# A change to a kernel

A Trainium2 kernel in raw Bass. Each change is traced through the code before it is run; then its result is given, and at the end why.

## The inputs

From the reference program:

~~~python
D_MODEL = 1024
BATCH = 1
SEQ = 256
DEPTH = 2
HEAD_DIM = 64
N_MOBA_HEADS = D_MODEL // (2 * HEAD_DIM)
N_DSA_HEADS = D_MODEL // (2 * HEAD_DIM)
MOBA_WIDTH = N_MOBA_HEADS * HEAD_DIM
DSA_WIDTH = N_DSA_HEADS * HEAD_DIM
MIX_WIDTH = MOBA_WIDTH + DSA_WIDTH
ROPE_THETA = 500000.0
ROPE_DIM = HEAD_DIM // 4
MOBA_BLOCK = 256
MOBA_TOPK = 3
MOBA_Q_CHUNK = 32
N_IDX_HEADS = 8
IDX_DIM = 64
DSA_TOPK = 256
DSA_Q_CHUNK = 64
D_FF = 2816
CONV_WIDTH = 3
NORM_EPS = 1e-6
N_MOD = 6
PROJ_WIDTH = 3 * MOBA_WIDTH + 3 * DSA_WIDTH + N_IDX_HEADS * IDX_DIM + IDX_DIM + N_IDX_HEADS
D_MIX = D_MODEL
S5_WIDTH = D_MIX // 2
S5_GROUP_CH = 16
S5_GROUPS = S5_WIDTH // S5_GROUP_CH
S5_STATE = 64
S5_CHUNK = 128
GLA_WIDTH = D_MIX - S5_WIDTH
GLA_HEADS = 4
GLA_DK = GLA_WIDTH // 2
GLA_HEAD_K = GLA_DK // GLA_HEADS
GLA_HEAD_V = GLA_WIDTH // GLA_HEADS
GLA_GATE_RANK = 16
GLA_GATE_TAU = 16.0
GLA_CHUNK = 64
IN_COLS = S5_WIDTH + 2 * GLA_DK + 2 * GLA_WIDTH + GLA_GATE_RANK
N_EXPERTS = 8
def setup_inputs(seed=0):
    out = dict(first_inputs(seed))
    for name, value in second_inputs(seed + 1).items():
        if name != "x":
            out[name + "_2"] = value
    return out
def setup_inputs(seed=0):
    import zlib
    import numpy as np
    out = dict(_drawn_inputs(seed))
    spreads = {}
    factors = {'g_post_mix': 3.225,
     'g_pre_ffn': 2.961,
     'b_conv': 3.409,
     'g_post_ffn': 4.053,
     'mod_b_2': 3.206,
     's5_lam_re_2': 64.0,
     's5_lam_im_2': 33.832,
     's5_log_dt_2': 35.912,
     's5_b_re_2': 35.408,
     's5_b_im_2': 54.616,
     's5_c_re_2': 43.696,
     's5_c_im_2': 38.544,
     's5_b_glu_2': 64.0,
     'gla_b_alpha_2': 8.0,
     'gla_head_gain_2': 5.808,
     'ln_mix_b_2': 2.721,
     'moe_b_router_2': 5.621,
     'ln_ffn_b_2': 2.839}
    for name, (base, spread) in spreads.items():
        noise = np.random.default_rng([zlib.crc32(name.encode()), seed]).standard_normal(out[name].shape)
        drawn = base * np.exp(spread * noise) if base else spread * noise
        out[name] = jnp.asarray(drawn.astype(out[name].dtype))
    for name, factor in factors.items():
        out[name] = (out[name] * factor).astype(out[name].dtype)
    return out
~~~

## The kernel

This version passes the check below. Parts that the changes do not touch are left out, as marked.

~~~python
import math
import numpy as np
import concourse.bass as bass
from concourse import mybir
F32 = mybir.dt.float32
F32R = mybir.dt.float32r
U8 = mybir.dt.uint8
ALU = mybir.AluOpType
ACT = mybir.ActivationFunctionType
AX = mybir.AxisListType
P = 128
D = 1024
S = 256
NT = S // P
KD = D // P
# ... lines 16 to 24 left out
NE = 8
CW = 256
# ... lines 27 to 33 left out
SLOT = KD * CW
NEG = -1e30
LOWEST = -3e38
TSPAN = 32
# ... lines 38 to 43 stand in the diff
GROUPS = FF[3] // MW
CAP = P
EXTRA = 2 * S // (CAP + 1)
TURNS = NE + EXTRA
# ... lines 48 to 54 left out
STEP = {what: j for j, what in enumerate(TURN)}
# ... lines 56 to 60 left out
def by_pool(j):
    return TURN[j][0] == "down" and TURN[j][2] == 1
# ... lines 63 to 68 left out
LN_FFN = 88
# ... lines 70 to 73 left out
def constants():
# ... lines 75 to 78 left out
    key = np.arange(S)
    query = p[:, None] + P * np.arange(NT)[None, :]
    causal = np.where(key[None, None, :] <= query[:, :, None], 0.0, NEG).astype(np.float32)
    levels = np.zeros((P, len(LEVELS), P), np.float32)
# ... lines 83 to 104 left out
        self.count, self.at, self.owner = {}, {}, {}
    def of(self, engine):
        return Done(self, engine)
    def until(self, *event):
        return self.sems[event[0]], self.known[event]
# ... lines 110 to 113 left out
class Done:
# ... lines 115 to 117 left out
        self.before = dict(self.signals.count)
    def end(self, *names):
        for n in names:
            self.signals.at["each", n] = self.signals.count[n] - self.before.get(n, 0)
# ... lines 122 to 125 left out
        s.at[event] = s.count[name]
# ... lines 127 to 134 left out
        s.at[event] = s.count[name]
# ... lines 136 to 146 left out
    return ("pe_tile", "up", l, 0, 2 * g + 1) if key[4] else ("pe_used", "up", l, g)
# ... lines 148 to 199 left out
def program(nc, A, out, sems, known):
    sig = Signals(sems, known)
    until, within = sig.until, sig.within
    sb = lambda name, cols, dt=F32: nc.alloc_sbuf_tensor(name, [P, cols], dt)[:, :]
    parts = {}
    def sb_split(name, cols):
        t = sb(name, cols)
        parts[name] = nc.alloc_sbuf_tensor_at(name + "_part", [P, cols], F32R, offset=nc.sbuf_base - 4 * cols)
        return t
    def split(ap):
        return bass.AP(parts[ap.tensor.name], ap.offset, ap.ap)
    def whole(ap):
        return split(ap).bitcast(F32)
    plan = chunk_plan()
    where = {key: i for i, (key, _) in enumerate(plan)}
    x = sb("x", NT * D).rearrange("p (t d) -> p t d", t=NT)
    xn = sb_split("xn", NT * D).rearrange("p (t d) -> p t d", t=NT)
    hT = sb_split("hT", KD * S).rearrange("p (k s) -> p k s", k=KD)
    ring = sb_split("ring", SLOTS * SLOT)
    mod_gate = sb("mod_gate", 3 * D).rearrange("p (m d) -> p m d", m=3)
    mod_col = sb("mod_col", 2 * 48).rearrange("p (b c) -> p b c", b=2)
    fused = sb("fused", 2 * KD).rearrange("p (b c) -> p b c", b=2)
    scale_col = sb("scale_col", 2 * KD).rearrange("p (b c) -> p b c", b=2)
    mod_acc = sb("mod_acc", CW)
    gate_pick = sb("gate_pick", 4 * P).rearrange("p (b c) -> p b c", b=4)
# ... lines 225 to 232 stand in the diff
    sin = sb("sin_sb", NT * 8).rearrange("p (t f) -> p t f", t=NT)
    levels = sb("levels_sb", len(LEVELS) * P, U8).rearrange("p (n i) -> p n i", n=len(LEVELS))
    parity = sb("parity_sb", P)
    before = sb("before_sb", NE * NE).rearrange("p (a b) -> p a b", a=NE)
    ones = sb("ones", P)
    prow = sb_split("prow", 6 * P).rearrange("p (n c) -> p n c", n=6)
    pcol = sb("pcol", 6 * P).rearrange("p (n c) -> p n c", n=6)
    crow = gate_pick[:, 0, :]
    dt_row = sb("dt_row", 4).rearrange("p (l g) -> p l g", l=2)
    c_act = sb("c_act", 2 * KD).rearrange("p (b k) -> p b k", b=2)
    s5p = sb("s5p", 2 * 5 * 16).rearrange("p (l v j) -> p l v j", l=2, v=5)
    s5t = sb("s5t", 12 * 16).rearrange("p (v j) -> p v j", v=12)
# ... lines 245 to 252 left out
    class Carve:
        def __init__(self, at=0):
            self.at = at
        def __call__(self, pattern, **sizes):
            n = math.prod(sizes.values())
            v = region[:, self.at:self.at + n]
            self.at += n
            assert self.at <= REGION, self.at
            names = " ".join(sizes)
            return v.rearrange(f"p ({names}) -> p {names}", **dict(list(sizes.items())[:-1])) if len(sizes) > 1 else v
    c1 = Carve()
    proj = c1("", t=NT, n=PROJ1)
    qk = c1("", b=4, c=4, s=S)
    kiT = c1("", s=S)
    kidup = c1("", t=NT, n=P)
    idx_r = c1("", b=2, s=512)
# ... lines 269 to 283 stand in the diff
    uT = c2("", c=4, s=S)
    gqT = c2("", c=2, s=S)
    gkT = c2("", c=2, s=S)
    aT = c2("", s=S)
# ... lines 288 to 290 left out
    work_at = c2.at
# ... lines 292 to 304 left out
    w_hi = [low("", n=SLOT), low("", n=SLOT), high("", n=SLOT), high("", n=SLOT)]
    hf_hi = [prow.rearrange("p n c -> p (n c)")[:, i * S:(i + 1) * S] for i in range(2)] + [low("", s=S), low("", s=S)]
    assert low.at <= work_at and high.at <= REGION
    hT_hi = xn.rearrange("p t d -> p (t d)").rearrange("p (k s) -> p k s", k=KD)
# ... lines 309 to 328 left out
    moe_hT_hi = cm("", b=2, n=MW)
    moe_y = cm("", n=D)
    place = cm("", t=NT, n=TURNS + 1)
    weight = cm("", t=NT, n=TURNS + 1)
# ... lines 333 to 338 stand in the diff
    def slot(key):
        i = where[key] % SLOTS
        return ring[:, i * SLOT:(i + 1) * SLOT]
    def loaded(key, r=None):
        i = where[key]
        n = 16 * (i // SLOTS + 1)
        return sems[f"slot_loaded{i % SLOTS}"], n if r is None else r * (16 * CHUNKS // SLOTS) + n
    def col(l, name, n=1, at=0):
        r = (PROW if l < 2 else PROW2)[name] + at
# ... lines 348 to 354 left out
    def source(key, turn=None):
# ... lines 356 to 375 left out
        if kind == "up":
# ... lines 377 to 380 left out
            return w[:, g * CW:(g + 1) * CW].rearrange("(k p) n -> p k n", p=P), KD, CW
        w = A["w_down"][li] if l < 2 else A["ffn_w_down_2"][0]
        return w[g * CW:(g + 1) * CW, :].rearrange("(k p) n -> p k n", p=P), 2, D
    def chunk(key):
        _, k, n = source(key)
        return slot(key)[:, 0:k * n].rearrange("p (k n) -> p k n", k=k)
    def hi_part(key):
# ... lines 388 to 393 stand in the diff
        return moe_hi[where[key] % SLOTS].rearrange("p (k n) -> p k n", k=k), chunk(key)
    def y_ready(l, stage, t):
        if t == 0:
# ... lines 397 to 406 left out
    with nc.Block() as block:
        @block.tensor
        def _(pe):
# ... lines 410 to 413 left out
            def bank(key, freed, among=None):
                among = among or usable[0]
                b = among[turn[0] % len(among)]
                turn[0] += 1
                if user[b]:
                    pe.wait_ge(*until(*user[b]))
                user[b] = freed
                bank_of[key] = b
                return psum[b]
# ... lines 423 to 426 left out
                m.then_inc(*done("pe_tile", *key))
# ... lines 428 to 432 left out
            def ada_sum(l, part, q, first):
                key = ("ada", l, q)
                pe.wait_ge(*loaded(key))
# ... lines 436 to 446 left out
                m.then_inc(*done("pe_tile", "columns", l, part))
# ... lines 448 to 452 left out
                m.then_inc(*done("pe_tile", "gate", l, h))
# ... lines 454 to 473 left out
                            m.then_inc(*done("pe_tile", "norm", l, stage, b))
                        elif b == 3:
                            m.then_inc(*done("norm_turned", l, stage))
            def hT_ready(l, stage):
                pe.wait_ge(*until("hT", l, stage, 2))
                pe.wait_ge(*until("hTd", l, stage, 3))
            def first_projections(l):
# ... lines 481 to 489 left out
                        m.then_inc(*done("pe_tile", "norm_t", l, t, b))
                def hT_half(t):
                    pe.wait_ge(*until("hT", l, "t", t, 2))
                    pe.wait_ge(*until("hTd", l, "t", t, 3))
                def half(i, t):
                    n, o = first[i]
                    key = ("in", l, n)
                    pe.wait_ge(*loaded(key))
# ... lines 498 to 502 left out
                        m.then_inc(*done("pe_tile", *key))
# ... lines 504 to 511 left out
            def in_tokens(l, n, among=None):
                key = ("in", l, n)
                pe.wait_ge(*loaded(key))
                w = chunk(key)
                nn = w.shape[2]
                o = bank(key, ("in_out", l, n), among).rearrange("p (t n) -> p t n", t=NT)
                for t in range(NT):
# ... lines 519 to 524 stand in the diff
                pe.wait_ge(*loaded(key))
                w = chunk(key)
                nn = w.shape[2]
                o = bank(key, ("in_out", l, n), among).rearrange("p (t n) -> p t n", t=NT)
                for i in range(-(-nn // P)):
                    r = min(P, nn - i * P)
                    for k in range(KD):
                        m = nc.tensor.matmul(o[0:r, i, :], w[:, k, i * P:i * P + r], hT[:, k, :],
                                             start=k == 0, stop=k == KD - 1)
                m.then_inc(*done("pe_tile", *key))
# ... lines 535 to 554 left out
                        m.then_inc(*done("pe_tile", "idx", l, t, n))
            def attention(l):
# ... lines 557 to 560 left out
                for u in range(len(UNITS1) + 2):
# ... lines 562 to 576 left out
                        m.then_inc(*done("pe_tile", "sc", l, u))
# ... lines 578 to 590 left out
                    if u >= 2:
# ... lines 592 to 600 left out
                        pe.wait_ge(*until("att_pT", l, u - 2))
                        for i, h in enumerate(heads):
                            for kb in range(t + 1):
                                at = (i * (t + 1) + kb) * P
# ... lines 605 to 607 left out
                        m.then_inc(*done("pe_tile", "pv", l, u - 2))
# ... lines 609 to 614 left out
            def out_projection(l):
# ... lines 616 to 625 left out
                for n in range(2):
                    pe.wait_ge(*loaded(("out", l, n)))
                    part(n, (0, 1)).then_inc(*done("pe_used", "out", l, n))
                pe.wait_ge(*loaded(("out", l, 2)))
                part(2, (0,))
                pe.wait_ge(*loaded(("out", l, 3)))
# ... lines 632 to 634 left out
            def product(o, a_hi, a_lo, b_hi, b_lo, start, stop):
                nc.tensor.matmul(o, split(a_hi), split(b_hi), start=start, stop=False, skip_group_check=True)
                nc.tensor.matmul(o, split(a_lo), split(b_hi), start=False, stop=False, skip_group_check=True)
                return nc.tensor.matmul(o, split(a_hi), split(b_lo), start=False, stop=stop, skip_group_check=True)
            def ffn(l):
                tiles = [None] * 4
                up_banks = range(3)
                def up(g):
                    keys = [("up", l, 0, g, m) for m in (0, 1)]
                    for i in range(2):
                        o = bank(("up", l, 0, 2 * g + i), ("up_out", l, 0, 2 * g + i), up_banks)
                        for m, key in enumerate(keys):
                            if i == 0:
                                pe.wait_ge(*until("w_lo", *key))
                            w, wh = chunk(key), hi_part(key)
                            for k in range(KD):
                                sl = slice(i * P, (i + 1) * P)
                                if (g, m, i, k % 2) == (0, 0, 0, 0):
                                    pe.wait_ge(*until("hT_lo", l, k // 2))
# ... lines 654 to 656 left out
                                last.then_inc(*done("pe_tile", "up", l, 0, 2 * g + i))
                            elif i == 1:
                                last.then_inc(*done("pe_used", "up", l, g))
                def down_part(f, t):
                    key = ("down", l, 0, f // 2)
                    w, wh = chunk(key), hi_part(key)
                    pe.wait_ge(*until("up_out", l, 0, f))
                    ts = slice(t * P, (t + 1) * P)
# ... lines 665 to 708 left out
            def mixer_two(l):
                norm_tiles(l, "mix")
# ... lines 711 to 721 left out
                def alpha_low():
                    o = bank(("lg", l), ("gla_z", l), (7,))
                    pe.wait_ge(*until("w_alpha", l))
                    pe.wait_ge(*until("in_out", l, 8))
# ... lines 726 to 728 left out
                    m.then_inc(*done("pe_tile", "lg", l))
# ... lines 730 to 737 left out
                        m.then_inc(*done("pe_tile", "bu", l, u, r))
# ... lines 739 to 756 left out
                    m.then_inc(*done("pe_tile", "s5o", l, u))
                pe.wait_ge(*until("bst", l, 1))
                pe.wait_ge(*until("in_out", l, 0))
                for u in range(10):
                    if u == 4:
                        pe.wait_ge(*until("in_out", l, 1))
# ... lines 763 to 780 left out
                pe.wait_ge(*loaded(key))
# ... lines 782 to 789 left out
                    m.then_inc(*done("pe_tile", "glu", l, b))
# ... lines 791 to 802 left out
                            m.then_inc(*done("pe_tile", "off", l, par))
                for n, half in enumerate(LEVELS):
# ... lines 805 to 807 left out
                    for t in range(NT):
                        for c in range(2):
                            for par in range(2):
                                r = 64 * par
                                at = c * S + t * P
# ... lines 813 to 816 left out
                                    m.then_inc(*done("pe_tile", "lv", l, n, par))
                pe.wait_ge(*until("off_out", l, 1))
                pe.wait_ge(*until("lv_out", l, len(LEVELS) - 1, 1))
                pe.wait_ge(*until("in_out", l, 5))
# ... lines 821 to 827 left out
                    m.then_inc(*done("pe_tile", "go", l, t))
# ... lines 829 to 835 left out
            def mixture():
# ... lines 837 to 852 left out
                def body(e, r):
                    now = (lambda *ev: until(*ev, e)) if r is None else (lambda *ev: within(r, 0, *ev, e))
                    for j, (what, g, a) in enumerate(TURN):
                        if j == 0:
                            pe.wait_ge(*(until("moe_xg_lo", "start") if r is None else within(r, 1, "moe_xg_lo", e)))
                        if what == "gate" and a == 0:
                            if g >= 2:
                                pe.wait_ge(*now("moe_h", g - 2))
                            elif r is not None:
                                pe.wait_ge(*within(r, 1, "moe_h", GROUPS - 1 - g, e))
                        if what == "down" and a == 0:
# ... lines 864 to 870 stand in the diff
                                hs = slice((2 * a + i) * P, (2 * a + i + 1) * P)
                                for c in range(2):
                                    cs = slice(c * 512, (c + 1) * 512)
                                    last = product(y_b[c], moe_hT_hi[:, g % 2, hs], moe_hT[:, g % 2, hs], wh[:, i, cs], w[:, i, cs],
                                                   g + a + i == 0, g == GROUPS - 1 and a + i == 2)
                        else:
                            o = up_b[2 * (g % 2) + (what == "up")]
                            for i in range(KD // 2):
                                k = a * (KD // 2) + i
                                last = product(o, xg_hi[:, k, :], xg[:, k, :], wh[:, i, :], w[:, i, :], k == 0, k == KD - 1)
                        last.then_inc(*done("moe_used", j, e))
                        if j in TURNED:
                            f = TURNED[j]
                            pe.wait_ge(*now("moe_h", f))
# ... lines 885 to 887 left out
                        if j in Z_AT and r is not None:
                            i = Z_AT[j]
                            pe.wait_ge(*(now("moe_added", i - 1) if i else now("moe_y", 1)))
                            spread_y(i, "moe_z", i, e)
                        if j == SPREAD_AT:
                            if r is not None:
                                pe.wait_ge(*now("moe_added", 3))
# ... lines 895 to 909 left out
                m.then_inc(*done("pe_tile", "places"))
# ... lines 911 to 927 left out
                             start=True, stop=True).then_inc(*done("pe_tile", "cT"))
# ... lines 929 to 937 left out
            norm_tiles(0, "mix")
# ... lines 939 to 941 left out
            for l in range(LAYERS):
                if l < 2:
                    if l == 0:
                        hT_ready(l, "mix")
                        ada_bank(0, 1, 7)
# ... lines 947 to 953 stand in the diff
                                ada_sum(0, 1, q, 8)
                        if i == 4:
                            indexer(l)
# ... lines 957 to 985 left out
                    m.then_inc(*done("pe_tile", "router"))
# ... lines 987 to 990 left out
        def _(sp):
            sp.dma_start(ident, A["const_ident"]).then_inc(*sig_sp.dma("ident_loaded"))
            sp.dma_start(crow[0:KD, :], A["c"][0].rearrange("(k p) -> k p", p=P)).then_inc(*sig_sp.dma("c_rows", 0))
            sp.dma_start(gate_pick[0:KD, 1, :], A["c_2"][0].rearrange("(k p) -> k p", p=P)).then_inc(*sig_sp.dma("c_rows", 1))
            body = where["moe", 3, "loop", 0]
            for i, (key, _) in enumerate(plan[:body]):
# ... lines 997 to 999 left out
                sp.dma_start(chunk(key), src).then_inc(sems[f"slot_loaded{i % SLOTS}"], 16)
            sp.wait_ge(*until("turns"))
            n = sp.value_load(turns[0:1, 0:1], min_val=NE - 1, max_val=TURNS - 1)
            with sp.Fori(0, n) as r:
                turn = sp.value_load(turns[0:1, bass.ds(r + 1, 1)], min_val=0, max_val=NE - 1)
                for c in range(CHUNKS):
# ... lines 1006 to 1009 left out
                    sp.dma_start(chunk(key), src).then_inc(sems[f"slot_loaded{(body + c) % SLOTS}"], 16)
# ... lines 1011 to 1017 left out
        def _(pool):
# ... lines 1019 to 1022 left out
            def table_start(l):
                nc.gpsimd.tensor_copy(eC[:, :, 0:1], s5p[:, l - 2, 1, :].unsqueeze(2)).then_inc(*done("pool_chain", l, "c0"))
                nc.gpsimd.tensor_copy(eS[:, :, 0:1], s5p[:, l - 2, 2, :].unsqueeze(2)).then_inc(*done("pool_chain", l, "s0"))
            def table_step(l, k, h0):
# ... lines 1027 to 1038 left out
                nc.gpsimd.tensor_tensor(oc, oc, ta, ALU.subtract).then_inc(*done("pool_chain", l, k, h0, 4))
                nc.gpsimd.tensor_tensor(os_, os_, tb, ALU.add).then_inc(*done("pool_chain", l, k, h0, 5))
            TABLE_STEPS = [(1 << i, h0) for i in range(8) for h0 in range(0, 1 << i, TSPAN)]
            def ffn(l):
                if l:
                    pool.wait_ge(*until(*y_free(l, "mix", 3)))
                    if l == 1:
                        pool.wait_ge(*until("s5_params"))
# ... lines 1047 to 1059 left out
                    nc.gpsimd.memset(stat[:, 63:64], 0.0).then_inc(*done("tables", l + 1))
            def mixture():
                def body(e, r):
                    for j in range(CHUNKS):
# ... lines 1064 to 1077 stand in the diff
                g, h = g5[:, u % 2], h5[:, u % 2]
                pool.wait_ge(*until("s5_g", l, u))
                if u == 0:
                    pool.wait_ge(*until("cst", l))
                if u >= 2:
                    pool.wait_ge(*until("pe_tile", "s5o", l, u - 2))
# ... lines 1084 to 1088 left out
                nc.gpsimd.tensor_tensor(h[:, 0], h[:, 0], p5[:, 0], ALU.subtract).then_inc(*done("pool_chain", l, "r", u, 4))
# ... lines 1090 to 1109 left out
                    pool.wait_ge(*(until("pe_tile", "norm", nl, nstage, 3) if t else until("norm_turned", nl, nstage)))
# ... lines 1111 to 1113 left out
            def powers(l, stage):
                nl, nstage = (l, "ffn") if stage == "mix" else (l + 1, "mix")
                for t in range(NT):
                    power(stat[:, 42 + t:43 + t], l, "post", stage, t)
                    if nl < 2:
# ... lines 1119 to 1126 stand in the diff
                    for u in range(8):
                        if u not in DVE_UNITS:
                            rotate(l, u)
                    pool.wait_ge(*until("s5_y", l, 1))
# ... lines 1131 to 1148 left out
        def _(act):
            done = sig_act
            def tile(*key):
                act.wait_ge(*until("pe_tile", *key))
                return psum[bank_of[key]]
            def run(out_, in_, func, *event, **kw):
                return nc.scalar.activation(out_, in_, func, **kw).then_inc(*done(*event))
# ... lines 1156 to 1164 left out
            def norm_out(l, stage):
                act.wait_ge(*until("scales", l, stage))
                scale, shift = modulation(l, stage)
                for b in (0, 2):
                    p_ = tile("norm", l, stage, b)
                    for i in range(2):
                        k = 2 * b + i
                        name = ("hT", l, stage, b) if i else ("hT_half", l, stage, b)
                        run(hT[:, k, :], p_[:, i * S:(i + 1) * S], ACT.Identity, *name,
                            scale=scale[:, k:k + 1], bias=shift[:, k:k + 1])
            def norm_halves(l):
                act.wait_ge(*until("scales", l, "mix"))
                scale, shift = modulation(l, "mix")
                for t in range(NT):
                    for b in (0, 2):
                        act.wait_ge(*until("pe_tile", "norm_t", l, t, b))
                        p_ = psum[bank_of["norm", l, "mix", b]]
                        for i in range(2):
                            k = 2 * b + i
                            name = ("hT", l, "t", t, b) if i else ("hT_half", l, "mix", t, b)
                            run(hT[:, k, t * P:(t + 1) * P], p_[:, i * S + t * P:i * S + t * P + P], ACT.Identity, *name,
                                scale=scale[:, k:k + 1], bias=shift[:, k:k + 1])
            def norm_split(l):
                act.wait_ge(*until("scales", l, "ffn"))
                scale, shift = modulation(l, "ffn")
                def high_part(b):
                    run(split(hT_hi[:, 2 * b:2 * b + 2, :]), hT[:, 2 * b:2 * b + 2, :], ACT.Copy, "hT_hi", l, b)
                for b in (0, 2):
                    p_ = tile("norm", l, "ffn", b)
                    for i in range(2):
                        k = 2 * b + i
                        run(hT[:, k, :], p_[:, i * S:(i + 1) * S], ACT.Identity, "hT_half", l, "ffn", b, i,
                            scale=scale[:, k:k + 1], bias=shift[:, k:k + 1])
                    act.wait_ge(*done.prev())
                    high_part(b)
                    act.wait_ge(*until("hTd", l, "ffn", b + 1))
                    high_part(b + 1)
            def in_out(l, n):
                p_ = tile("in", l, n).rearrange("p (t n) -> p t n", t=NT)
                nn = min(CW, PROJ1 - n * CW)
                run(proj[:, :, n * CW:n * CW + nn], p_[:, :, 0:nn], ACT.Copy, "in_out", l, n)
            def post_squares(l, stage, t):
                act.wait_ge(*until(*y_ready(l, stage, t)))
                act.wait_ge(*done.prev())
                for c in range(2):
                    i = 2 * t + c
                    if c:
# ... lines 1212 to 1231 stand in the diff
                    norm_halves(l)
                else:
                    norm_out(l, "mix")
                if l == 0:
                    later_constants()
# ... lines 1237 to 1245 stand in the diff
                            run(qk[:, 0, 2 * j:2 * j + 2, :].rearrange("p c s -> p (c s)"), p_, ACT.Copy, "qk_out", l, "qi", j)
                        p_ = tile("kiT", l)
                        run(kiT, p_[:, 0:S], ACT.Copy, "kiT_out", l)
# ... lines 1249 to 1257 left out
                for b, name in ((1, "mq"), (2, "mk")):
                    for j in range(2):
                        p_ = tile("qk", l, b, name, j)
                        run(qk[:, b, 2 * j:2 * j + 2, :].rearrange("p c s -> p (c s)"), p_, ACT.Copy, "qk_out", l, name, j,
                            scale=0.125 if b == 1 else 1.0)
                for u, (g, t, n) in enumerate(UNITS1):
                    if g == 1 and (t, n) == (0, 0):
                        for b, name in ((0, "dq"), (3, "dk")):
                            for j in range(2):
                                p_ = tile("qk", l, b, name, j)
                                run(qk[:, b, 2 * j:2 * j + 2, :].rearrange("p c s -> p (c s)"), p_, ACT.Copy, "qk_out", l, name, j,
                                    scale=0.125 if b == 0 else 1.0)
                    act.wait_ge(*until("att_max", l, u))
                    if u >= 2:
                        act.wait_ge(*until("pe_tile", "pT", l, u - 2))
# ... lines 1273 to 1353 left out
            def mixture():
                def leading_part(e, r, j):
                    key = ("moe", 3, e, j)
                    act.wait_ge(*loaded(key, r))
# ... lines 1358 to 1362 left out
                    hi, w = moe_parts(e, j)
                    run(split(hi), w, ACT.Copy, "moe_hi", j, e)
                def picked(e, r):
                    for b in range(2):
                        act.wait_ge(*(until("moe_picked", b, e) if r is None else within(r, 0, "moe_picked", b, e)))
                        for i in range(4):
                            k = 4 * b + i
                            run(xg[:, k, :], psum[2 + b][:, i * CAP:(i + 1) * CAP], ACT.Identity, "moe_xg", k, e,
                                scale=scale_col[:, 1, k:k + 1], bias=mod_col[:, 1, 24 + k:25 + k])
                    act.wait_ge(*(until("moe_xg", KD - 1, e) if r is None else within(r, 0, "moe_xg", KD - 1, e)))
# ... lines 1373 to 1376 left out
                def body(e, r):
                    now = (lambda *ev: until(*ev, e)) if r is None else (lambda *ev: within(r, 0, *ev, e))
                    silu = {STEP["gate", g, 1] + 3: g for g in range(GROUPS)}
                    turned = {min(j + 3, CHUNKS - 1): g for j, g in TURNED.items()}
                    for j in range(CHUNKS):
# ... lines 1382 to 1386 left out
                        if j in silu:
                            g = silu[j]
                            act.wait_ge(*now("moe_used", STEP["gate", g, 1]))
                            if g:
                                act.wait_ge(*now("moe_h", g - 1))
# ... lines 1392 to 1394 left out
                        if j == SPREAD_AT + 3:
                            act.wait_ge(*now("moe_spread_t"))
# ... lines 1397 to 1399 left out
                        if j in turned:
                            g = turned[j]
                            act.wait_ge(*now("moe_turned", g))
                            run(split(moe_hT_hi[:, g % 2, :]), psum[4], ACT.Copy, "moe_hT_hi", g, e)
                act.wait_ge(*until("pe_tile", "router"))
# ... lines 1405 to 1417 left out
            def leading(key):
                chunks = ffn_chunks(key[1])
                i = chunks.index(key)
                act.wait_ge(*loaded(key))
# ... lines 1422 to 1442 left out
            def ffn(l):
                groups = ffn_groups(l)
                for g in range(groups):
# ... lines 1446 to 1450 left out
                    for f in (2 * g, 2 * g + 1):
                        p_ = tile("up", l, 0, f)
                        if l < 2:
                            if g:
                                act.wait_ge(*until("up_act", l, 0, f - 2))
                            run(ffn_tmp[:, f % 2, :], p_[:, 0:S], ACT.Identity, "tap", l, f,
                                scale=col(l, "w_conv", 1, 44 + f), bias=col(l, "b_conv", 1, f))
# ... lines 1458 to 1540 left out
        def _(dve):
# ... lines 1542 to 1544 left out
                dve.wait_ge(*until("pe_tile", *key))
# ... lines 1546 to 1549 left out
            def link():
                chain[0] += 1
                return done("dve_chain", chain[0])
# ... lines 1553 to 1566 left out
                    dve.wait_ge(*until("pe_tile", "gate", l, h - 2))
# ... lines 1568 to 1622 left out
                        dve.wait_ge(*until("pe_tile", "norm_t", l, t, b))
# ... lines 1624 to 1634 left out
                    v.tensor_tensor(split(h), h, whole(hT_hi[:, 2 * b:2 * b + 2, :]), ALU.subtract).then_inc(*done("hT_lo", l, b))
# ... lines 1636 to 1719 left out
                            dve.wait_ge(*until("pe_tile", "pv", l, u - 3))
                        v.tensor_copy(att_pT[:, (u - 1) % 2, :], p_).then_inc(*done("att_pT", l, u - 1))
# ... lines 1722 to 1724 left out
                            dve.wait_ge(*until("pe_tile", "pv", l, u - 2))
# ... lines 1726 to 1884 left out
                            v.tensor_tensor(split(w), w, whole(hi), ALU.subtract).then_inc(*done("moe_lo", j, e))
# ... lines 1886 to 1987 left out
                v.tensor_scalar(TH, TH, pi, -pi, ALU.min, ALU.max).then_inc(*done("s5_angle", l))
# ... lines 1989 to 2019 left out
                v.tensor_tensor(fi, fi, M, ALU.mult).then_inc(*(done("s5_params") if l == 3 else link()))
# ... lines 2021 to 2026 left out
            def s5(l):
# ... lines 2028 to 2031 left out
                def c_parts():
                    fr, fi = (s5p[:, l - 2, i, :].unsqueeze(2).broadcast_to([P, 16, 32]) for i in (3, 4))
                    cr, ci, o0, o1, tmp = (a.rearrange("p c (j n) -> p (c j) n", n=32) for a in
# ... lines 2035 to 2052 left out
                def gate_sums():
                    dve.wait_ge(*until("gla_ln", l))
                    v.scalar_tensor_tensor(gz[:, 0], gb, 0.0, gz[:, 1], ALU.min, ALU.subtract).then_inc(*link())
# ... lines 2056 to 2062 left out
                    dve.wait_ge(*until("pe_tile", "s5o", l, 4 * qq + 3))
# ... lines 2064 to 2070 left out
                for u in range(8):
# ... lines 2072 to 2081 left out
                    v.tensor_tensor(re, w5[:, 1], re, ALU.subtract).then_inc(*link())
# ... lines 2083 to 2092 left out
                    if u in DVE_UNITS:
                        gg, h = g5[:, u % 2], h5[:, u % 2]
                        dve.wait_ge(*until("pe_tile", "s5o", l, u - 2))
# ... lines 2096 to 2100 left out
                        v.tensor_tensor(h[:, 0], h[:, 0], w5[:, 0], ALU.subtract).then_inc(*link())
# ... lines 2102 to 2112 left out
            def gla(l):
                dve.wait_ge(*until("gla_zero", l, 2))
                dve.wait_ge(*until("in_out", l, 3))
# ... lines 2116 to 2118 left out
                def factors(m):
# ... lines 2120 to 2123 left out
                    v.tensor_tensor(d[:, :, 0:h], mid, b[:, :, 0:h], ALU.subtract).then_inc(*link())
                    v.tensor_tensor(d[:, :, h:2 * h], b[:, :, h:2 * h], mid, ALU.subtract).then_inc(*done("gla_d", l, h))
# ... lines 2126 to 2129 left out
                        dve.wait_ge(*until("pe_tile", "off", l, 1) if m == 2 else until("pe_tile", "lv", l, m - 3, 1))
# ... lines 2131 to 2154 left out
                for t in range(NT):
                    dve.wait_ge(*until("go_ssq", l, t, 3))
                    rstd(stat[:, 36:40], stat[:, 20 + 4 * t:24 + 4 * t], 1.0 / P, 1e-6, l, "gla", t)
                    if t == 0:
                        dve.wait_ge(*until("in_out", l, 7))
# ... lines 2160 to 2167 left out
            def route():
# ... lines 2169 to 2174 left out
                v.tensor_tensor(sh, lg, m1[:, :, 0:1].broadcast_to([P, NT, NE]), ALU.subtract).then_inc(*done("moe_shift"))
                for t in range(NT):
# ... lines 2177 to 2182 left out
                    v.tensor_tensor(same, same, before, ALU.mult).then_inc(*link())
# ... lines 2184 to 2217 left out
            for l in range(LAYERS):
                if l == 1:
                    norm_halves(l)
                else:
# ... lines 2222 to 2235 stand in the diff
                            after()
# ... lines 2237 to 2242 stand in the diff
                            indexer_sum(l)
                        if i == 10:
                            dve.wait_ge(*until("in_out", l, 9))
                            rope(l, 1536, 16, "rope", l, 1)
# ... lines 2247 to 2310 left out
~~~

## The check

Each version is built for the chip and then run in the instruction-level simulator with its race detector on. The run must end, and the outputs must be finite and agree with the reference within bounds. A version can fail by a data race, a semaphore race, a deadlock, NaN or inf, wrong values, a read of memory that it has not written, or a refusal by the build. The simulator fills memory that was never written with NaN and refuses most reads of bytes that still belong to an earlier tile.

## Change 1, to the kernel above

~~~diff
--- before.py
+++ after.py
@@ -38,6 +38,7 @@
 QI, KI, WI = 3072, 3584, 3648
 ALPHA = float(np.float32((2.0 * 2) ** 0.25))
 PROJ_ORDER = [12, 13, 14, 0, 1, 2, 3, 6, 7, 8, 9, 4, 5, 10, 11]
+IN_WHOLE = 3
 LEVELS = [64, 32, 16, 8, 4, 2, 1, 0]
 DVE_UNITS = (7,)
 MW = 2 * CW
@@ -225,8 +226,9 @@
     ada_rows = sb("ada_rows_sb", ADA)
     c_wide = sb("c_wide", KD * (AT + 32)).rearrange("p (k c) -> p k c", k=KD)
     rows = sb("rows", 2 * D).rearrange("p (m d) -> p m d", m=2)
-    hf = sb_split("hf", 4 * S).rearrange("p (b s) -> p b s", b=4)
-    ffn_tmp = sb("ffn_tmp", 4 * S).rearrange("p (b s) -> p b s", b=4)
+    ffn_rows = sb_split("ffn_rows", 8 * S)
+    hf = ffn_rows[:, 0:4 * S].rearrange("p (b s) -> p b s", b=4)
+    ffn_tmp = ffn_rows[:, 4 * S:8 * S].rearrange("p (b s) -> p b s", b=4)
     ident = sb("ident_sb", P)
     causal = sb("causal_sb", NT * S).rearrange("p (t s) -> p t s", t=NT)
     cos = sb("cos_sb", NT * 8).rearrange("p (t f) -> p t f", t=NT)
@@ -269,15 +271,18 @@
     idx_acc = c1("", t=NT, s=S)
     idx_work = c1("", t=NT, s=S)
     dsa_mask = c1("", t=NT, s=S)
-    att_s = c1("", b=2, s=512)
-    att_p = c1("", b=2, s=512)
-    att_pT = c1("", b=2, s=512)
     rope_t = c1("", v=4, t=NT, h=16, f=8)
     top8 = c1("", t=NT, n=8)
     w_idx = c1("", t=NT, n=8)
     att_nm = c1("", u=12, h=4)
     att_rs = c1("", g=2, t=NT, h=NH)
     att_ri = c1("", g=2, t=NT, h=NH)
+    in_at = c1.at
+    att_s = c1("", b=2, s=512)
+    att_p = c1("", b=2, s=512)
+    att_pT = c1("", b=2, s=512)
+    ci = Carve(in_at)
+    in_hi = [ci("", n=SLOT), ci("", n=SLOT), ffn_rows]
     c2 = Carve()
     eC = c2("", j=16, s=S)
     eS = c2("", j=16, s=S)
@@ -333,6 +338,7 @@
     moe_hi = [cm("", n=SLOT) for _ in range(SLOTS - 1)] + [hT.rearrange("p k s -> p (k s)")]
     turns = nc.alloc_sbuf_tensor("turns", [P, TURNS], mybir.dt.int32)[:, :]
     junk = ffn_tmp.rearrange("p b s -> p (b s)")
+    level_rows = idx_r.rearrange("p b s -> p (b s)")
     psum = [nc.alloc_psum_tensor(f"bank{i}", [P, 512], F32)[:, :] for i in range(8)]
     bank_of = {}
     sig_pe, sig_act, sig_dve, sig_pool, sig_sp = (sig.of(e) for e in ("pe", "act", "dve", "pool", "sp"))
@@ -388,6 +394,9 @@
         _, k, n = source(key)
         i = ffn_chunks(key[1]).index(key)
         return w_hi[i % len(w_hi)].rearrange("p (k n) -> p k n", k=k)
+    def in_part(l, n):
+        key = ("in", l, n)
+        return in_hi[(PROJ_ORDER.index(n) - IN_WHOLE) % len(in_hi)].rearrange("p (k n) -> p k n", k=KD), chunk(key)
     def moe_parts(e, j):
         key = ("moe", 3, e, j)
         _, k, n = source(key)
@@ -519,6 +528,19 @@
                     for k in range(KD):
                         m = nc.tensor.matmul(o[:, t, 0:nn], hT[:, k, t * P:(t + 1) * P], w[:, k, :],
                                              start=k == 0, stop=k == KD - 1)
+                m.then_inc(*done("pe_tile", *key))
+            def in_tokens_split(l, n):
+                key = ("in", l, n)
+                if n == PROJ_ORDER[IN_WHOLE]:
+                    for b in range(4):
+                        pe.wait_ge(*until("hT_lo", l, "in", b))
+                pe.wait_ge(*until("w_lo_pool", "in", l, n))
+                wh, w = in_part(l, n)
+                o = bank(key, ("in_out", l, n)).rearrange("p (t n) -> p t n", t=NT)
+                for t in range(NT):
+                    ts = slice(t * P, (t + 1) * P)
+                    for k in range(KD):
+                        m = product(o[:, t, :], hT_hi[:, k, ts], hT[:, k, ts], wh[:, k, :], w[:, k, :], k == 0, k == KD - 1)
                 m.then_inc(*done("pe_tile", *key))
             def in_features(l, n, among):
                 key = ("in", l, n)
@@ -864,7 +886,7 @@
                             pe.wait_ge(*now("moe_hT_lo", g))
                             if g == 0 and r is not None:
                                 pe.wait_ge(*now("moe_y", 1))
-                        pe.wait_ge(*now("moe_lo_pool" if by_pool(j) else "moe_lo", j))
+                        pe.wait_ge(*now("w_lo_pool" if by_pool(j) else "moe_lo", j))
                         wh, w = moe_parts(e, j)
                         if what == "down":
                             for i in range(2):
@@ -947,7 +969,9 @@
                     else:
                         first_projections(l)
                     for i, n in enumerate(PROJ_ORDER):
-                        if l == 0 or i >= 2:
+                        if i >= IN_WHOLE:
+                            in_tokens_split(l, n)
+                        elif l == 0 or i >= 2:
                             in_tokens(l, n)
                         if l == 0:
                             for q in ([8 + i] if i < 14 else [22, 23]):
@@ -1064,14 +1088,14 @@
                         if by_pool(j):
                             pool.wait_ge(*(until("moe_hi", j, e) if r is None else within(r, 0, "moe_hi", j, e)))
                             hi, w = moe_parts(e, j)
-                            nc.gpsimd.tensor_tensor(split(w), w, whole(hi), ALU.subtract).then_inc(*done("moe_lo_pool", j, e))
+                            nc.gpsimd.tensor_tensor(split(w), w, whole(hi), ALU.subtract).then_inc(*done("w_lo_pool", j, e))
                 body("first", None)
                 pool.wait_ge(*until("turns"))
                 n = pool.value_load(turns[0:1, 0:1], min_val=NE - 1, max_val=TURNS - 1)
                 done.begin()
                 with pool.Fori(0, n) as r:
                     body("loop", r)
-                done.end("moe_lo_pool")
+                done.end("w_lo_pool")
             def rotate(l, u):
                 qq, i = u // 4, u % 4
                 c, s = eC[:, 8 * qq + i:8 * qq + i + 5:4, :], eS[:, 8 * qq + i:8 * qq + i + 5:4, :]
@@ -1119,8 +1143,14 @@
                         power(stat[:, 32 + t:33 + t], nl, "norm", nstage, t)
             for t in range(NT):
                 power(stat[:, 32 + t:33 + t], 0, "norm", "mix", t)
+            def in_low_parts(l):
+                for n in PROJ_ORDER[IN_WHOLE:]:
+                    pool.wait_ge(*until("w_hi", "in", l, n))
+                    hi, w = in_part(l, n)
+                    nc.gpsimd.tensor_tensor(split(w), w, whole(hi), ALU.subtract).then_inc(*done("w_lo_pool", "in", l, n))
             for l in range(LAYERS):
                 if l < 2:
+                    in_low_parts(l)
                     power(stat[:, 36:40], l, "o")
                     powers(l, "mix")
                 else:
@@ -1212,20 +1242,27 @@
                         act.wait_ge(*until("y_gated", l, stage, t, 1))
                     run(junk[:, c * 512:(c + 1) * 512], psum[bank_of["y", l, stage, i]], ACT.Square, "y_ssq", l, stage, i,
                         accum_out=stat[:, 8 + i:9 + i])
-            def s5_params():
+            def s5_steps():
                 for l in (2, 3):
                     act.wait_ge(*done.prev())
                     run(s5t[:, l - 2, :], col(l, "s5_log_dt_2", 16), ACT.Exp, "s5_dt", l)
-                for l in (2, 3):
-                    act.wait_ge(*until("s5_angle", l))
-                    run(s5p[:, l - 2, 0, :], s5t[:, 2, :], ACT.Exp, "s5_exp", l)
-                    run(s5p[:, l - 2, 2, :], s5t[:, 4, :], ACT.Sin, "act_chain", l, "s5sin")
-                    run(s5t[:, 5, :], s5t[:, 4, :], ACT.Sin, "s5_sin", l, scale=0.5)
+            def s5_angles(l):
+                act.wait_ge(*until("s5_angle", l))
+                run(s5p[:, l - 2, 0, :], s5t[:, 2, :], ACT.Exp, "s5_exp", l)
+                run(s5p[:, l - 2, 2, :], s5t[:, 4, :], ACT.Sin, "act_chain", l, "s5sin")
+                run(s5t[:, 5, :], s5t[:, 4, :], ACT.Sin, "s5_sin", l, scale=0.5)
+            def in_leading(l, i):
+                n = PROJ_ORDER[i]
+                act.wait_ge(*loaded(("in", l, n)))
+                if i >= IN_WHOLE + len(in_hi):
+                    act.wait_ge(*until("pe_tile", "in", l, PROJ_ORDER[i - len(in_hi)]))
+                hi, w = in_part(l, n)
+                run(split(hi), w, ACT.Copy, "w_hi", "in", l, n)
             def later_constants():
                 act.wait_ge(*until("ssq", 0, "mix", 1))
                 for name, t_ in (("rope_cos", cos.rearrange("p t f -> p (t f)")), ("rope_sin", sin.rearrange("p t f -> p (t f)")),
                                  ("causal", causal.rearrange("p t s -> p (t s)")), ("parity", parity),
-                                 ("levels", junk), ("before", before.rearrange("p a b -> p (a b)"))):
+                                 ("levels", level_rows), ("before", before.rearrange("p a b -> p (a b)"))):
                     act.dma_start(t_, A["const_" + name]).then_inc(*done.dma("const_dma", name))
             def mixer_one(l):
                 if l:
@@ -1237,9 +1274,20 @@
                     load_gate_bias(0)
                 load_rows(l, "mix")
                 if l == 1:
-                    s5_params()
+                    s5_steps()
+                act.wait_ge(*(until("hTd", 1, "t", 1, 3) if l else until("hTd", 0, "mix", 3)))
+                for b in range(4):
+                    run(split(hT_hi[:, 2 * b:2 * b + 2, :]), hT[:, 2 * b:2 * b + 2, :], ACT.Copy, "hT_hi", l, "in", b)
+                for i in range(len(in_hi)):
+                    in_leading(l, IN_WHOLE + i)
+                if l == 1:
+                    s5_angles(2)
                 for i, n in enumerate(PROJ_ORDER):
                     in_out(l, n)
+                    if i >= IN_WHOLE and i + len(in_hi) < len(PROJ_ORDER):
+                        in_leading(l, i + len(in_hi))
+                    if l == 1 and i == IN_WHOLE:
+                        s5_angles(3)
                     if i == 4:
                         for j in range(2):
                             p_ = tile("qk", l, 0, "qi", j)
@@ -2222,14 +2270,18 @@
                     norm(l, "mix")
                 if l == 1:
                     s5_params(2)
-                    s5_params(3)
                     v.tensor_copy(c_wide[:, :, AT], c_act[:, 1, :]).then_inc(*done("c_second"))
                 if l < 2:
                     for i, n in enumerate(PROJ_ORDER):
                         if i == 2:
                             if l == 0:
                                 dve.wait_ge(*until("const_dma", "before"))
-                                v.tensor_copy(levels.rearrange("p n i -> p (n i)"), junk).then_inc(*link())
+                                v.tensor_copy(levels.rearrange("p n i -> p (n i)"), level_rows).then_inc(*link())
+                            dve.wait_ge(*until("pe_tile", "in", l, PROJ_ORDER[IN_WHOLE - 1]))
+                            for b in range(4):
+                                dve.wait_ge(*until("hT_hi", l, "in", b))
+                                h = hT[:, 2 * b:2 * b + 2, :]
+                                v.tensor_tensor(split(h), h, whole(hT_hi[:, 2 * b:2 * b + 2, :]), ALU.subtract).then_inc(*done("hT_lo", l, "in", b))
                             dve.wait_ge(*until("in_out", l, 14))
                             v.tensor_scalar(w_idx, proj[:, :, WI:WI + 8], float(np.float32(8 ** -0.5)), None, ALU.mult).then_inc(*link())
                             rope(l, QI, 9, "rope", l, 2)
@@ -2237,6 +2289,8 @@
                             for h in range(2):
                                 v.tensor_copy(kidup[:, :, HD * h:HD * h + HD], proj[:, :, KI:KI + HD])\
                                     .then_inc(*(done("kidup", l) if h else link()))
+                            if l == 1:
+                                s5_params(3)
                         if i == 6:
                             dve.wait_ge(*until("in_out", l, 3))
                             rope(l, 0, 16, "rope", l, 0)
~~~

### Trace

1. Hunks in order.
 - `IN_WHOLE = 3` is added.
 - `hf` and `ffn_tmp` become halves of one `sb_split` buffer, `ffn_rows` (8*S = 2048 columns).
 - In `c1`, `att_s`, `att_p` and `att_pT` move to the end. `in_hi` is two SLOTs carved from `in_at`, plus `ffn_rows`.
 - `level_rows` is a view of `idx_r`.
 - `in_part` is added.
 - PE gains `in_tokens_split`, which waits on `hT_lo` and `w_lo_pool`.
 - `moe_lo_pool` is renamed `w_lo_pool` in PE and Pool.
 - Pool gains `in_low_parts`.
 - ACT splits `s5_params` into `s5_steps` and `s5_angles`, and gains `in_leading` and four `hT_hi` copies.
 - The levels DMA lands in `level_rows`.
 - DVE gains four in-place subtractions on `hT`, and `s5_params(3)` moves into the `i == 2` block.

2. Shapes. PROJ1 = 3072 + 512 + 64 + 8 = 3656, so chunk 14 is 72 wide and the others 256. PROJ_ORDER[0:3] is 12, 13, 14, so every split chunk is 256 wide. `in_part` needs KD*256 = 2048 columns, which is one SLOT and exactly the size of `ffn_rows`. Output `o[:, t, :]` is 256 columns, and two t fill a 512-column bank. The `start` at t = 1 clears the bank's written-bits after t = 0 has finished accumulating, which leaves t = 0's data intact. Shapes agree.

3. Operand aliases. `split` looks up `parts[ap.tensor.name]`. `ffn_rows`, `xn`, `hT` and `ring` are `sb_split`. The allocation of `region` is left out, but `moe_hT_hi`, carved by `cm`, already goes through `split`. `hf` views keep a partner under the name `ffn_rows`. Legal as printed.

4. Weight buffer rotation. Index i uses buffer (i-3) mod 3: i = 3, 4, 5 use 0, 1, 2, then i = 6 uses 0. For i = 6 `in_leading` waits `("pe_tile", "in", l, PROJ_ORDER[3])`. That product waited `w_lo_pool`, so Pool's read of `hi` is finished too. For i = 13 the wait is on index 10. Pool waits `w_hi` before subtracting, and PE waits `w_lo_pool` before reading. The rotation is ordered at first, middle and last trips.

5. Shared bytes of `in_hi`. Two SLOTs are 4096 columns and the attention buffers 3072, so `in_hi` reaches 1024 columns beyond `c1`; the `Carve` assertion bounds it. Attention scores are evacuated after `pe_tile "sc"`, issued after all projections on PE, where the Trainium skill's TensorE page has matmuls complete in program order. The `ffn_rows` third was `junk`; at layer 0 `later_constants` waits `ssq` 0 mix 1 before it is reused. At layer 1, `done.prev()` in `s5_steps` covers ACT's last `junk` write. Closed on the printed lines.

6. Levels constant. The DMA writes `idx_r`, and DVE copies it after `const_dma "before"`, the last DMA issued. The DMA wait form is unchanged. The indexer that writes `idx_r` needs `rope` and `kidup`, which follow that copy on DVE. No conflict shows.

7. Possible deadlock. Before any `in_out`, ACT waits for chunks 3, 4 and 5 to load. PE can run indexes 0 to 2 without ACT's `in_out` if enough banks exist; the value of `usable` and of SLOTS is left out. At layer 1 ACT then takes `s5_angles(2)`, whose angle DVE makes in `s5_params(2)` from `s5_dt`, already issued. `s5_angles(3)` comes after `in_out` at i = 3. DVE issues `hT_lo` before waiting `in_out` 14, then reaches `s5_params(3)`; ACT has already done index 2. No cycle appears.

8. In-place `hT`. DVE waits `pe_tile` of PROJ_ORDER[2] (chunk 14) and `hT_hi` for each b, so the full-precision readers and ACT's read are over. PE waits four `hT_lo`. This direction is ordered.

9. Pool renaming. `done.begin()` copies the counts, and `end` subtracts them, so the increments from `in_low_parts` do not enter the per-turn number. The waits carry `("w_lo_pool", j, e)` and `("w_lo_pool", "in", l, n)`, which are distinct keys.

10. The `hT_hi` copies: who writes their sources? The lines are `act.wait_ge(*(until("hTd", 1, "t", 1, 3) if l else until("hTd", 0, "mix", 3)))` and then `run(split(hT_hi[:, 2 * b:2 * b + 2, :]), hT[:, 2 * b:2 * b + 2, :], ACT.Copy, ...)` for b = 0..3. Columns for b = 1 and 3 come from DVE, which `hTd` 3 covers. Columns for b = 0 and 2 are written by ACT itself, in `norm_out` or `norm_halves`, under `hT` and `hT_half`. Does `hTd` cover these? It is DVE's event, and nothing printed makes it depend on ACT's `hT` writes.

11. Layer 1: `s5_steps` runs first and does `act.wait_ge(*done.prev())`, so the ACT writes from `norm_halves` have completed. Ordered.

12. Layer 0: the ACT sequence is `norm_out(0, "mix")`, then `later_constants` (waiting `ssq`, an event before the norm, then DMAs), `load_gate_bias(0)`, `load_rows(0, "mix")`, no `s5_steps`, the `hTd` wait, and the copy of b = 0. The reads are hT[:, 0:2] and hT[:, 4:6], ACT's own recent outputs. No printed ACT wait names `("hT", 0, "mix", 0)` or `2`; PE's `hT_ready` waits on `2`, but on PE. The bodies of the two load helpers are left out.

13. Is program order on ACT enough? The skill's VectorE page reports that a same-engine read after write without a semaphore can be stale, including a ScalarE accumulator output used as the next op's scale. The kernel treats it so: `norm_split` has `act.wait_ge(*done.prev())` between writing hT for b and `high_part(b)`, and `picked` waits `moe_xg` KD-1 before its copies. The new layer 0 path has the same dependency without such a wait.

14. Space: `ffn_rows` replaces the same total, and `c1` is only permuted. No growth of note.

15. Weighing. The rotation, in-place subtraction, renaming and S5 order close on printed lines. What remains is layer 0's unordered ACT write of `hT` (b = 0 and 2) followed by ACT's read of the same bytes, present on every schedule unless an unseen load helper waits on ACT's own count. The forecast is a data race report there, with doubt because of those left-out helper bodies.

Verdict before the run: it fails with a data race (chance of passing: 36 in 100).

### Result

The version failed with a data race.

~~~text
RaceCondition: Single-core race (core 0)
READ(hT) without proper synchronization with prior op WRITE(hT) which is Activation instruction #45, but this READ is only synchronized with Activation instructions through #44.
Prior Instruction I-11754 : ACT Activation wait:S[pe_tile]>=4 out=[dt.float32@hT_set:[[2048, 128], [1, 256]]] in=[dt.float32@bank0_set:[[512, 128], [1, 256]], dt.float32@mod_col_set:[[96, 128], [1, 1]], dt.float32@scale_col_set:[[16, 128], [1, 1]], 0] func=ActivationFunctionType.Identity  update:S[hT_half]++1
Current Instruction I-11770 : ACT Activation wait:S[hTd]>=2 out=[dt.float32r@xn_part_49_set:[[2048, 128], [1, 512]]] in=[dt.float32@hT_set:[[2048, 128], [1, 512]], 0, 1, 0] func=ActivationFunctionType.Copy  update:S[hT_hi]++1
~~~

## Trying a fix

Steps 10, 12 and 13 found this. The pair is `norm_out`'s `hT_half` write, Activation instruction #45, and the first new `hT_hi` copy, I-11770, which waits only `hTd` at 2 and is ordered through #44. The copy needs ACT's own `hT` event for b = 2.

~~~diff
--- before.py
+++ after.py
@@ -1276,4 +1276,5 @@
                 if l == 1:
                     s5_steps()
+                act.wait_ge(*(until("hT", 1, "t", 1, 2) if l else until("hT", 0, "mix", 2)))
                 act.wait_ge(*(until("hTd", 1, "t", 1, 3) if l else until("hTd", 0, "mix", 3)))
                 for b in range(4):
~~~

The `hT` event of b = 2 is the last activation of `norm_out`, so its completion covers all four ACT writes, the `hT_half` ones included; layer 1 gets the same explicit wait. The increments precede the wait on ACT, so no cycle is added, and no space or count changes. The doubt is a second fault behind this one: the early waits for three loaded chunks against the left-out ring length, or the reused `region` and `ffn_rows` bytes. Chance of passing: 70 in 100.

The patched version passed the check.

The run confirms that `until("hT", 0, "mix", 2)` closes the layer 0 race and that neither feared second fault shows in the simulator; the patched version was not run on a chip. It cures the fault: the copies now start after ACT's last `hT` write. The layer 1 half adds order beyond need if `done.prev()` in `s5_steps`, whose body is left out, waits for ACT's latest event, as step 11 takes it; no run tested that half alone. Nothing of the change is given up.

## Why change 1 failed

The rule that the message applies: a read needs a wait that reaches the writer's own completion, and on the same engine too a wait or an explicit drain. The code agrees: `norm_split` puts `act.wait_ge(*done.prev())` before `high_part(b)`. Before the change no printed ACT line of this path read `hT`, and PE waits `hT` 2 and `hTd` 3 in `hT_ready`.

The chip's harm is unclear: the VectorE page measured stale same-engine reads, but also that one intervening DVE op removes them, and here three `hT` activations stand between the k = 0 write and the first copy, and two between the k = 1 write and that copy.

The trace in hindsight. Step 12 decided it, with step 10, which had already seen that `hTd` belongs to DVE. The message confirms that the left-out load helpers supply no such wait, the doubt that step 15 kept open. Step 5 is false in one point: `ffn_rows` is `hf` and `ffn_tmp` together, and `junk` names only `ffn_tmp`, so its "closed" leaves the `hf` half untraced. Step 7's "chunks 3, 4 and 5" are indexes of `PROJ_ORDER`; the chunks are 0, 1 and 2. Step 4 takes i = 13 as the last trip, but `PROJ_ORDER` has 15 entries: the last is i = 14, which waits on index 11 in the same form. Step 6 rested on the left-out form of `done.dma`, step 7 left `usable` and SLOTS open, and step 3 rested on a left-out allocation. The run of the patched version reports no fault in any of these.

To carry over. When a change adds an instruction that reads tiles filled by two engines, check that its waits (or, for the reading engine's own writes, an explicit drain) reach the last write of each, by that write's event or one ordered after it, the reading engine's own included; a wait on the other engine's event does not cover them unless that event is itself ordered after them.
